# A change to a kernel

A Trainium2 kernel in Tile. Each change is traced through the code before it is run; then its result is given, and at the end why.

## The inputs

From the reference program:

~~~python
D_MODEL = 1024
BATCH = 1
SEQ = 512
DEPTH = 1
CHUNK = 64
HEAD_DIM = 64
D_RWKV = 512
D_ATT = 512
D_MIX = D_RWKV + D_ATT
N_RWKV_HEADS = D_RWKV // HEAD_DIM
N_ATT_HEADS = D_ATT // HEAD_DIM
LORA_W = 64
LORA_A = 64
N_LEFT_CHUNKS = 8
BAND = (N_LEFT_CHUNKS + 1) * CHUNK
REL_CLIP = 128
N_REL = CHUNK + REL_CLIP
RMS_EPS = 1e-6
GN_EPS = 64e-5
D_SHIFT = 4 * D_RWKV + LORA_W + LORA_A
D_IN = D_SHIFT + 4 * D_ATT
D_MIX_2 = D_MODEL
SSD_WIDTH = D_MIX_2 // 2
SSD_HEAD_DIM = 64
SSD_HEADS = SSD_WIDTH // SSD_HEAD_DIM
SSD_GROUPS = 2
SSD_STATE = 128
SSD_CONV = 4
SSD_CHUNK = 128
ATTN_WIDTH = D_MIX_2 // 4
ATTN_HEAD_DIM = 64
ATTN_HEADS = ATTN_WIDTH // ATTN_HEAD_DIM
ATTN_BLOCK = 128
CONV_WIDTH = D_MIX_2 - SSD_WIDTH - ATTN_WIDTH
CONV_KERNEL = 31
XBC_WIDTH = SSD_WIDTH + 2 * SSD_GROUPS * SSD_STATE
D_IN_2 = SSD_WIDTH + XBC_WIDTH + SSD_HEADS + 3 * ATTN_WIDTH + ATTN_HEADS + 2 * CONV_WIDTH
N_EXPERT_GROUPS = 4
EXPERTS_PER_GROUP = 8
TOP_K = 2
D_EXPERT = 512
def setup_inputs(seed=0):
    out = dict(first_inputs(seed))
    for name, value in second_inputs(seed + 1).items():
        if name != "x":
            out[name + "_2"] = value
    return out
def setup_inputs(seed=0):
    import zlib
    import numpy as np
    out = dict(_drawn_inputs(seed))
    spreads = {}
    factors = {'b_ada': 3.905,
     'w2': 4.417,
     'k_k': 8.0,
     'k_a': 5.31,
     'lnx_g': 4.336,
     'lnx_b': 8.0,
     'q_norm_g': 8.0,
     'k_norm_g': 8.0,
     'rel_bias': 5.151,
     'norm_mix_g_2': 6.496,
     'ssd_conv_b_2': 7.637,
     'ssd_d_2': 200.0,
     'ssd_norm_g_2': 7.919,
     'fox_f_bias_2': 3.531,
     'fox_norm_g_2': 8.0,
     'cm_conv_b_2': 8.0,
     'cm_ln_g_2': 8.0,
     'cm_ln_b_2': 8.0,
     'norm_ffn_g_2': 5.35,
     'b_router_group_2': 8.0,
     'b_router_expert_2': 8.0,
     'final_norm_g_2': 22.637}
    for name, (base, spread) in spreads.items():
        noise = np.random.default_rng([zlib.crc32(name.encode()), seed]).standard_normal(out[name].shape)
        drawn = base * np.exp(spread * noise) if base else spread * noise
        out[name] = jnp.asarray(drawn.astype(out[name].dtype))
    for name, factor in factors.items():
        out[name] = (out[name] * factor).astype(out[name].dtype)
    return out
~~~

## The kernel

This version passes the check below. Parts that the changes do not touch are left out, as marked.

~~~python
from contextlib import ExitStack, contextmanager
from heapq import heappop, heappush
import numpy as np
import concourse.bacc as bacc
import concourse.bass as bass
import concourse.tile as tile
from concourse import mybir
from concourse.bass_utils import run_bass_kernel_spmd
F32 = mybir.dt.float32
F32R = mybir.dt.float32r
I32 = mybir.dt.int32
AF = mybir.ActivationFunctionType
ALU = mybir.AluOpType
AX = mybir.AxisListType
PSUM = bass.MemoryType.PSUM
NT = 4
NEG = -3.0e38
KD = 8
# ... lines 19 to 61 left out
def pack_inputs(i):
# ... lines 63 to 94 left out
    tiles = lambda w: np.ascontiguousarray(w.reshape(8, 128, -1, 128).transpose(2, 1, 0, 3))
# ... lines 96 to 101 left out
    a["wout2"] = tiles(i["w_out_2"][0])
# ... lines 103 to 120 left out
    for q, (_, v) in enumerate(CONSTS):
        a[f"const{q}"] = v
    a["iota"] = np.ascontiguousarray(np.broadcast_to(np.arange(1024, dtype=np.float32), (128, 1024)))
    wrt = np.concatenate([i["w_router_group_2"][0], i["w_router_expert_2"][0]], axis=1)
    a["wr"] = np.ascontiguousarray(wrt.reshape(8, 128, 36).transpose(1, 0, 2).reshape(128, 288))
    wx = np.empty((32, 12, 128, 1024), np.float32)
    for u, n in enumerate(("w_gate_2", "w_up_2")):
# ... lines 128 to 133 left out
class View:
# ... lines 135 to 142 left out
    def rearrange(self, *a, **k):
        return View(self.ap.rearrange(*a, **k), self.inst)
    def unsqueeze(self, *a):
        return View(self.ap.unsqueeze(*a), self.inst)
    def to_broadcast(self, *a):
        return View(self.ap.to_broadcast(*a), self.inst)
# ... lines 149 to 163 left out
        self.rec, self.name = rec, name
    def __getattr__(self, op):
        return lambda *a, **k: self.rec.add(self.name, op, a, k)
class Recorder:
    ACT_SETS = ({"Exp", "Tanh", "Square", "Copy", "Identity"}, {"Ln", "Exp", "Square", "Copy", "Identity"})
    def __init__(self, tc, areas, banks, where=None):
        self.tc, self.nc = tc, tc.nc
# ... lines 171 to 176 stand in the diff
        self.tensor, self.vector, self.scalar, self.gpsimd, self.sync = (
            Engine(self, n) for n in ("tensor", "vector", "scalar", "gpsimd", "sync"))
    def tile(self, shape, dtype, name="", space="sb", area=None):
        n = 1
        for s in shape[1:]:
            n *= s
        inst = len(self.insts)
        at = self.where[inst] if self.where else 0
        if space == "ps":
            ap = self.banks[at][:shape[0], :n]
            self.insts.append(("ps", n, name, at))
        else:
            area = area or ("r" if dtype == F32R else "i" if dtype == I32 else "f")
            ap = self.areas[area][:shape[0], at:at + n]
            self.insts.append((area, n, name, at))
        if len(shape) == 3:
            ap = ap.rearrange("p (a b) -> p a b", b=shape[2])
        elif len(shape) == 4:
            ap = ap.rearrange("p (a b c) -> p a b c", b=shape[2], c=shape[3])
        return View(ap, inst)
    def load(self, eng, view, top, after=None):
        reg = ("reg", len(self.ops))
        self.add(eng, "values_load", (), {"in_": view, "top": top, "reg": reg, "after": after})
        return reg
    def scatter(self, dram, idx, src, top):
        self.add("gpsimd", "dma_scatter", (dram,), {"in_": src, "idx": idx, "top": top})
    def gather(self, dst, dram, idx):
        self.add("gpsimd", "dma_gather", (dst,), {"in_": dram, "idx": idx})
    def dram(self, ap, name):
        self.insts.append(("d", 0, name, 0))
        return View(ap, len(self.insts) - 1)
    def dram_out(self, ap):
        return self.dram(ap, "out")
    def keep(self, shared):
        self.tail = []
        def walk(v):
            if isinstance(v, View):
                self.tail.append(v)
            elif isinstance(v, dict):
# ... lines 216 to 221 left out
    def adopt(self, shared):
# ... lines 223 to 226 left out
        if isinstance(shared, dict):
# ... lines 228 to 231 left out
    def add(self, eng, op, a, k):
        reads, writes = [], []
        for i, v in enumerate(a):
# ... lines 235 to 241 left out
        if self.joined is not None:
            self.joined.append(len(self.ops))
        if self.ranked:
            self.ranks[len(self.ops)] = len(self.ranks)
        self.ops.append((eng, op, a, k, reads, writes))
    @contextmanager
    def together(self):
        self.joined = []
        yield
        for i in self.joined:
            self.groups[i] = self.joined
        self.joined = None
# ... lines 254 to 258 left out
    def flex(self, *forms):
        eng, op, a, k = forms[0]
        self.add(eng, op, a, k)
        if len(forms) > 1:
            self.forms[len(self.ops) - 1] = [(e, o, aa, kk) + self.ops[-1][4:] for e, o, aa, kk in forms]
    def copy(self, out, in_, scale=None):
        on = ("scalar", "vector")
        f = {"scalar": ("activation", (out, in_, AF.Copy), {} if scale is None else {"scale": scale}),
             "vector": ("tensor_copy", (out, in_), {}) if scale is None else ("tensor_scalar", (out, in_, scale, None, ALU.mult), {}),
             "gpsimd": ("tensor_copy", (out, in_), {}) if scale is None else ("tensor_scalar", (out, in_, scale, None, ALU.mult), {})}
        self.flex(*[(e,) + f[e] for e in on])
    def tt(self, out, a, b, op):
        self.vector.tensor_tensor(out, a, b, op)
    def arrange(self, times=None, far=0, areas=None, fresh=True):
        count = len(self.insts)
        if times is None:
            a, b, far, close = range(len(self.ops)), range(len(self.ops)), FAR, CLOSE
        else:
            (a, b), close = times, min(far, CLOSE_T)
        born, dies, begin, end = [None] * count, [-1] * count, [0.0] * count, [0.0] * count
        for i, o in enumerate(self.ops):
            for v in o[4] + o[5]:
                k = v.inst
                if born[k] is None:
                    born[k], begin[k] = i, a[i]
                dies[k], end[k] = i, max(end[k], b[i])
# ... lines 285 to 291 stand in the diff
            todo = [k for k in range(count) if self.insts[k][0] == area and born[k] is not None and k not in self.adopted]
            long = lambda k: dies[k] - born[k] > LONG
            home_of = [(home[3], home[3] + home[1], born[k], dies[k], begin[k], end[k]) for k, home in self.adopted.items() if home[0] == area]
            first = {}
            def rank(k):
                n = self.insts[k][1]
                c, v = (0, -n) if long(k) else (1, -n) if n >= BIG else (2, born[k])
# ... lines 299 to 301 left out
            def spot(k, q):
                n, f, l, tf, tl = self.insts[k][1], born[k], dies[k], begin[k], end[k]
# ... lines 304 to 316 left out
            def fit():
                m = len(home_of)
                for k in sorted(todo, key=rank):
# ... lines 320 to 324 left out
            if fresh:
                for _ in range(TRIES):
# ... lines 327 to 333 left out
            for q, k in enumerate(todo):
                n = self.insts[k][1]
                box[m + q] = where[k], where[k] + n, born[k], dies[k], begin[k], end[k]
            for _ in range(AGAIN):
                for q, k in enumerate(todo):
# ... lines 339 to 342 left out
    def cost(self, o, warm=True):
# ... lines 344 to 349 left out
        if eng == "tensor":
            passes, m, n, _ = self.mm(o)
# ... lines 352 to 383 left out
    def mm(o):
        if o[1] == "transpose":
            v = o[4][0].ap
            return 1, v.shape[0], 2 * v.shape[0], v.shape[0]
        l, r = o[3]["lhsT"].ap, o[3]["rhs"].ap
        m = n = 1
        for s in l.shape[1:]:
            m *= s
        for s in r.shape[1:]:
            n *= s
        if "float32r" in str(r.dtype):
            return 1, m, n, l.shape[0]
        return 2, m, 2 * n, l.shape[0]
    def shape(self, o):
        _, m, _, rows = self.mm(o)
        size = lambda v: 32 if v <= 32 else 64 if v <= 64 else 128
        return size(rows), size(m)
    def pieces(self, v):
# ... lines 402 to 407 left out
        row = (self.banks[0] if a == "ps" else self.areas[a]).shape[1]
# ... lines 409 to 421 left out
    def depend(self):
        ops, grp = self.ops, self.groups
# ... lines 424 to 440 left out
        for j, o in enumerate(ops):
            preds = {}
            if o[0] == "tensor":
                key = o[5][0].inst
# ... lines 445 to 448 left out
            wr = [x for v in o[5] for x in self.pieces(v)]
# ... lines 450 to 498 left out
        for _ in range(n):
# ... lines 500 to 514 left out
    def schedule(self, need=None):
        ops, grp = self.ops, self.groups
# ... lines 517 to 551 left out
        for k, (a, m, _, _) in enumerate(self.insts):
            if a == "ps" and (first[k] is not None or k in self.adopted):
                lo = 0 if k in self.adopted else first[k]
                hi = n if k in self.adopted or span[k] >= 1 << 30 else first[k] + span[k]
# ... lines 556 to 580 left out
        def seek(k, now):
# ... lines 582 to 586 left out
            key = (a, m, how)
# ... lines 588 to 655 left out
        order = []
# ... lines 657 to 676 left out
        while len(order) < n:
# ... lines 678 to 699 left out
            if e == "scalar" and aset is not None:
                keep = [i for i in cand if self.op(i, e)[1] != "activation" or self.func(self.op(i, e)) in aset]
# ... lines 702 to 705 left out
            if e == "tensor" and shape is not None:
                keep = [i for i in cand if self.shape(ops[i]) == shape]
# ... lines 708 to 721 left out
            for i in grp.get(i, (i,)):
# ... lines 723 to 744 left out
                end = free[e] = t + c
                self.start[i] = t
                if self.kind(i) == "dma":
                    dma_free = max(dma_free, t + 1700) + self.dbytes(i) / RATE
                    end = dma_free
# ... lines 750 to 768 left out
        self.order = order
# ... lines 770 to 772 left out
        self.ops = [self.ops[i] for i in perm]
# ... lines 774 to 776 left out
        self.at = {j: new[i] for j, i in self.at.items()}
        self.ranks = {new[i]: r for i, r in self.ranks.items()}
    def keys(self, lead):
        key = list(self.start)
# ... lines 781 to 784 left out
    def best(self, rounds):
        kept, need = None, None
        for r in range(rounds + 1):
            places = self.schedule(need)
# ... lines 789 to 792 left out
        self.makespan, places, self.order, self.start, self.fin, self.chosen = kept
        return places
    def follow(self, other):
        self.order, self.makespan, self.start, self.fin = other.order, other.makespan, other.start, other.fin
# ... lines 797 to 840 left out
TAIL2 = 3
BIAS = {"vector": 1.6}
PRE, MOREW = 14, "g" * 8 + "f" * 8
AHEAD = 1.5
AHEAD_FROM = 30
LASTN = 1
# ... lines 847 to 850 left out
Y2_ORDER = (6, 7, 0, 1, 2, 3, 4, 5)
# ... lines 852 to 854 left out
ITER = 4
# ... lines 856 to 858 left out
NEXP = 32
WIN = 96
# ... lines 861 to 873 left out
def trace(R, T, off, dbg=None, stop=None):
    def mmps(name="mm", tag="mm", bufs=2, shape=(128, 512)):
        return R.tile(list(shape), F32, name, "ps")
    C = {}
# ... lines 878 to 900 left out
    nhalf = R.tile([128, 8], F32, "nhalf")
    R.gpsimd.memset(nhalf, -0.5)
    th = R.tile([128, 16], F32, "th")
    R.scalar.activation(th, cc, AF.Tanh, scale=0.5)
# ... lines 905 to 914 left out
                R.tensor.matmul(p[32 * j:32 * j + 32], lhsT=C["ident"][0:2, bias[j // 2]:bias[j // 2] + 1].to_broadcast([2, 32]),
                                rhs=rows[:, 512 * (j % 2):512 * (j % 2) + 512], start=True, stop=False, tile_position=(0, 32 * j))
# ... lines 917 to 934 left out
            R.tensor.transpose(p[:, 128 * m:128 * m + 128], r[:, 128 * m:128 * m + 128], C["ident"])
# ... lines 936 to 945 left out
    H = [mat("hhi"), mat("hlo")]
    ALL = slice(0, 512)
    HALF = (slice(0, 256), slice(256, 512))
    def split_h(k, src, G, SH, rx, ts=ALL):
        h = R.tile([128, ts.stop - ts.start], F32, "hf")
        hi, lo = H[0][k][:, ts], H[1][k][:, ts]
        R.vector.scalar_tensor_tensor(h, src[:, ts], G, rx, ALU.mult, ALU.mult)
        R.scalar.activation(hi, h, AF.Identity, bias=SH)
# ... lines 954 to 957 left out
        R.tensor.matmul(p, lhsT=C["ones"], rhs=tot, start=True, stop=True)
# ... lines 959 to 961 left out
        R.scalar.activation(o, o, AF.Exp, scale=-0.5)
        return o
    quads = R.tile([128, 1], F32, "quads")
    R.vector.tensor_reduce(quads, C["ident"].rearrange("p (q r) -> p q r", r=32)[:, :, 0], AX.X, ALU.add)
    tot = None
    for k in range(KD):
# ... lines 968 to 971 left out
        tot = sq
# ... lines 973 to 993 left out
    def wsplit(src, n=1024, raw=None):
        if raw is None:
            raw = load([128, n], src, "wraw")
        hi = R.tile([128, n], F32R, "whi")
        R.copy(hi, raw)
        lo = R.tile([128, n], F32R, "wlo")
        R.tt(lo, raw, hi.bitcast(F32), ALU.subtract)
        return hi, lo
    def proj_k(p, hi, lo, k, ks=range(KD), first=0, ts=ALL):
        a, b = (t[:, 128 * (k - first):128 * (k - first) + 128] for t in (hi, lo))
        R.tensor.matmul(p, lhsT=a, rhs=H[0][k][:, ts], start=(k == ks[0]), stop=False)
        R.tensor.matmul(p, lhsT=a, rhs=H[1][k][:, ts], start=False, stop=False)
        R.tensor.matmul(p, lhsT=b, rhs=H[0][k][:, ts], start=False, stop=(k == ks[-1]))
    def proj_c(src, ks=range(KD)):
        hi, lo = wsplit(src)
# ... lines 1009 to 1045 left out
        R.scalar.activation(o, p, AF.Copy, scale=om[:, j:j + 1])
# ... lines 1047 to 1050 left out
    def head_sums(p, sq):
        hi, lo = R.tile([128, 512], F32R, "sqh"), R.tile([128, 512], F32R, "sql")
        R.copy(hi, sq)
        R.tt(lo, sq, hi.bitcast(F32), ALU.subtract)
        R.tensor.matmul(p, lhsT=bdr, rhs=hi, start=True, stop=False)
        R.tensor.matmul(p, lhsT=bdr, rhs=lo, start=False, stop=True)
# ... lines 1057 to 1080 left out
    HS = (slice(0, 64), slice(64, 128))
# ... lines 1082 to 1092 left out
            R.tensor.transpose(p[:, 128 * q:128 * q + 128], src[:, 2 * q:2 * q + 2].rearrange("p c n -> p (c n)"), C["ident"])
        v = p[:, 0:64 * NC].rearrange("p (q h n) -> p q h n", h=2, n=64)
        return [(h, g, v[HS[g], :, h]) for h in range(2) for g in range(2)]
    def rwkv_unit(lane, pr, half, kx, kk, vx, rx, gx, st_):
# ... lines 1097 to 1099 left out
        ts = slice(W * half, W * half + W)
        kx, kk, vx, rx, gx = (v3(t[:, ts]) for t in (kx, kk, vx, rx, gx))
        mm = R.tensor.matmul
        p = rps("pz")[:, :W]
        mm(p, lhsT=wa2[0:64, cs_], rhs=tw[:, ts], start=True, stop=True)
        sth = t256("sth")
        R.scalar.activation(sth, v3(p), AF.Tanh, scale=0.5, bias=hw0[:, c1])
# ... lines 1107 to 1116 left out
        R.scalar.activation(Ei, cm, AF.Exp, scale=-1.0)
# ... lines 1118 to 1122 left out
        mm(p, lhsT=wa2[64:128, cs_], rhs=wa[64:128, ts], start=True, stop=True)
        ath = t256("ath")
        R.scalar.activation(ath, v3(p), AF.Tanh, scale=0.5, bias=ha0[:, c1])
# ... lines 1126 to 1154 left out
            R.tensor.transpose(pt[:, 128 * c:128 * c + 128], BK[:, c], C["ident"])
# ... lines 1156 to 1194 left out
            R.tensor.transpose(flat(pf), fl(Tm), C["ident"])
# ... lines 1196 to 1244 left out
        Y = view(rps("py"), 64)
        for o, whole, w in ((p, True, slice(128, 192)), (Y, False, slice(64, 128))):
# ... lines 1247 to 1252 left out
        S = st_[0] if st_ else None
# ... lines 1254 to 1257 left out
        S2 = R.tile([128, 64], F32, "S")
# ... lines 1259 to 1288 left out
        mm(p, lhsT=C["bd"], rhs=fl(rk), start=True, stop=True)
# ... lines 1290 to 1292 left out
        R.scalar.activation(gth, gx, AF.Tanh, scale=0.5)
# ... lines 1294 to 1308 left out
        R.scalar.activation(kk, kx, AF.Square, scale=Pc["k_k"][:, c1])
# ... lines 1310 to 1313 left out
        R.scalar.activation(kk, kk, AF.Exp, scale=-0.5)
# ... lines 1315 to 1333 left out
    def qk_norm(j, g, name):
# ... lines 1335 to 1339 left out
        ps = mmps("pss")
# ... lines 1341 to 1343 left out
        R.scalar.activation(sq, sq, AF.Exp, scale=-0.5)
# ... lines 1345 to 1359 left out
    def scores(parts, h, qt, n):
        Q, K, L = parts
        ts = slice(128 * qt, 128 * qt + 128)
        S = mmps("S")[:, :n]
        R.tensor.matmul(S, lhsT=Q[h][:, ts], rhs=K[h][:, :n], start=True, stop=False)
        R.tensor.matmul(S, lhsT=Q[h][:, ts], rhs=L[h][:, :n], start=False, stop=True)
# ... lines 1366 to 1369 left out
        R.vector.tensor_tensor_reduce(P_, S, bias, 1.0, NEG, ALU.add, ALU.max, accum_out=mx)
        R.vector.tensor_scalar(mx, mx, -1.0, None, ALU.mult)
        sm = R.tile([128, 1], F32, "sm")
        R.scalar.activation(P_, P_, AF.Exp, bias=mx, accum_out=sm)
# ... lines 1374 to 1379 left out
            R.tensor.transpose(pt[:, 128 * c:128 * c + 128], src[:, 128 * c:128 * c + 128], C["ident"])
# ... lines 1381 to 1396 left out
        R.scalar.activation(sg, p, AF.Tanh, scale=0.5)
# ... lines 1398 to 1425 left out
        for _ in att_stream():
# ... lines 1427 to 1430 left out
    Yd = R.dram(T["yscr"], "Yd")
# ... lines 1432 to 1435 left out
    A = {}
    def ada_stream():
        r = yield from ada(0, 2048, [0, 1])
        A["g"] = R.tile([128, 16], F32, "G1")
# ... lines 1440 to 1471 left out
    def token_product(lhi, llo, tiles, n, done, ts=(range(NT),)):
        ps = [mmps("tp")[:, :n] for _ in range(NT)]
        parts = [(wsplit(src, nk * n), nk) for src, nk in tiles] if len(ts) > 1 else [(src, nk) for src, nk in tiles]
        for some in ts:
            k = 0
            for w, nk in parts:
                hi, lo = w if len(ts) > 1 else wsplit(w, nk * n)
# ... lines 1479 to 1488 left out
    def spread(r, j, name, n=2):
        o = R.tile([128, 512 * n], F32, name)
        for q in range(n):
            p = mmps("sp")
            R.tensor.matmul(p, lhsT=C["ident"][0:r.shape[0], 32 * (j + q):32 * (j + q) + 1].to_broadcast([r.shape[0], 128]), rhs=r, start=True, stop=True)
            R.copy(o[:, 512 * q:512 * q + 512], p)
        return o
    def out_product(yk, ks, w, gate, x, done, tail):
        H[:] = [mat("yhi"), mat("ylo")]
        for k in ks:
            split(H[0][k], H[1][k], yk[k])
        src = lambda m: w[m].rearrange("p k c -> p (k c)")
        def add(m, p, ts):
            R.vector.scalar_tensor_tensor(x[m][:, ts], p[:, ts], gate[:, m:m + 1], x[m][:, ts], ALU.mult, ALU.add)
            done(m, ts)
        for m in range(KD - tail):
            add(m, proj_c(src(m), ks), ALL)
        last = range(KD - tail, KD)
        parts = {m: (mmps(), *wsplit(src(m))) for m in last}
        for ts in HALF:
            for m in last:
                p, hi, lo = parts[m]
                for k in ks:
                    proj_k(p[:, ts], hi, lo, k, ks, ts=ts)
        for ts in HALF:
            for m in last:
                add(m, parts[m][0], ts)
    vec = load([128, 64], T["vec"], "vec")
    wr = R.tile([128, 8, 36], F32, "wr")
    R.sync.dma_start(wr.rearrange("p k c -> p (k c)"), T["wr"])
    G3, SH3 = A["f"]
    p = mmps("lgb")[:, :36]
    for k in range(KD):
        R.tensor.matmul(p, lhsT=SH3[:, k:k + 1].to_broadcast([128, 128]), rhs=wr[:, k], start=(k == 0), stop=(k == KD - 1))
    lgb = R.tile([128, 36], F32, "lgb")
    R.tt(lgb, p, vec[:, 28:64], ALU.add)
    R.tt(wr, wr, G3.unsqueeze(2).to_broadcast([128, 8, 36]), ALU.mult)
    x1 = []
    for m in range(KD):
        x1.append(R.tile([128, 512], F32, "x1"))
        R.sync.dma_start(x1[m], T["xt"][m])
    tot = [None, None]
    def squares(m, ts):
        sq = R.tile([128, ts.stop - ts.start], F32, "xsq")
        R.scalar.activation(sq, x1[m][:, ts], AF.Square)
        if ts != ALL:
            h = HALF.index(ts)
            R.tt(sq, sq, tot[h], ALU.add)
            tot[h] = sq
        else:
            if m:
                R.tt(sq, sq, whole[0], ALU.add)
            whole[0] = sq
            tot[:] = [sq[:, h] for h in HALF]
    whole = [None]
# ... lines 1544 to 1552 left out
    for ts, part in zip(HALF, tot):
# ... lines 1554 to 1560 left out
    y2 = [y2s[:, k] for k in range(4)] + [y2f[:, k] for k in range(2)] + y2c
# ... lines 1562 to 1572 left out
    sp = R.tile([128, NT, 12], F32, "sp")
    R.vector.scalar_tensor_tensor(sp, arg, -1.0, arg, ALU.mult, ALU.min)
    R.scalar.activation(sp, sp, AF.Exp)
    R.scalar.activation(sp, sp, AF.Ln, bias=1.0)
# ... lines 1577 to 1599 left out
        R.scalar.activation(u, p, AF.Identity, scale=cw4[:, j, 3:4], bias=cb4[:, j:j + 1])
# ... lines 1601 to 1611 left out
        R.scalar.activation(zs, p, AF.Tanh, scale=0.5)
# ... lines 1613 to 1633 left out
                R.tensor.transpose(pt[:, 128 * j:128 * j + 128], xc[j][:, ts], C["ident"])
# ... lines 1635 to 1641 left out
                R.tensor.transpose(pt[:, 128 * g:128 * g + 128], Bc[g][:, ts], C["ident"])
# ... lines 1643 to 1696 left out
            pt = mmps("yt")
            for j in range(4):
                R.tensor.transpose(pt[:, 128 * j:128 * j + 128], yc[:, 128 * j:128 * j + 128], C["ident"])
# ... lines 1700 to 1718 left out
        R.tensor.transpose(pt, cum, C["ident"])
# ... lines 1720 to 1726 left out
                R.tensor.matmul(p[:, 128 * t:128 * t + 128], lhsT=C["ident"][0:16, r:r + 1].to_broadcast([16, 128]), rhs=cT, start=True, stop=True)
# ... lines 1728 to 1755 left out
            pt = mmps("yt")[:, 0:256]
            for j in range(2):
                R.tensor.transpose(pt[:, 128 * j:128 * j + 128], o[:, 128 * j:128 * j + 128], C["ident"])
# ... lines 1759 to 1761 left out
    def cnv_stream():
# ... lines 1763 to 1788 left out
        for j in range(2):
            R.tensor.matmul(p, lhsT=C["ones"], rhs=vs[j], start=(j == 0), stop=(j == 1))
# ... lines 1791 to 1798 left out
        for j in range(2):
            R.tensor.matmul(p, lhsT=C["ones"], rhs=sq[j], start=(j == 0), stop=(j == 1))
# ... lines 1801 to 1803 left out
        R.scalar.activation(rv, rv, AF.Exp, scale=-0.5)
        for j in range(2):
# ... lines 1806 to 1809 left out
            R.tt(y2[6 + j], sq[j], vs[j], ALU.mult)
        yield
    three = [ssd_stream(), fox_stream(), cnv_stream()]
    run([(three[i], w, 1) for i, w in B_ORDER])
    if stop == "y2":
        for k in range(KD):
            dbg("y2", (k, slice(None)), y2[k])
        return
    loaded = []
# ... lines 1819 to 1850 stand in the diff
        for t in range(NT):
            p = mmps("tr")
            for k in range(4):
                R.tensor.transpose(p[:, 128 * k:128 * k + 128], x1[4 * h + k][:, 128 * t:128 * t + 128], C["ident"])
            R.copy(xs_[t][:, 512 * h:512 * h + 512], p)
    for t in range(NT):
# ... lines 1857 to 1882 stand in the diff
        m = t_([NT], name + "m")
        R.vector.tensor_reduce(m, v, AX.X, ALU.max)
        e = t_([NT, n], name + "e")
        R.tt(e, v, m.unsqueeze(2).to_broadcast([128, NT, n]), ALU.is_equal)
        R.tt(e, e, C["desc"][:, 8 - n:].unsqueeze(1).to_broadcast([128, NT, n]), ALU.mult)
        mm = t_([NT], name + "mm")
        R.vector.tensor_reduce(mm, e, AX.X, ALU.max)
        o = t_([NT, n], name + "o")
        R.tt(o, e, mm.unsqueeze(2).to_broadcast([128, NT, n]), ALU.is_equal)
        return m, o
    lgg = lg[:, :, 0:4]
    gm, og = first_max(lgg, 4, "g")
    ge = t_([NT, 4], "ge")
    R.tt(ge, lgg, gm.unsqueeze(2).to_broadcast([128, NT, 4]), ALU.subtract)
# ... lines 1897 to 1902 left out
    og4 = og.unsqueeze(3).to_broadcast([128, NT, 4, 8])
    R.tt(v4(e4), v4(lg[:, :, 4:36]), og4, ALU.mult)
# ... lines 1905 to 1910 left out
    wts = t_([2, NT], "wts")
# ... lines 1912 to 1917 left out
    R.tt(wts[:, 0], den, pg, ALU.mult)
    R.tt(wts[:, 1], wts[:, 0], ex, ALU.mult)
    OH = []
    for o in (o1, o2):
        oh = t_([NT, 32], "oh")
        R.tt(v4(oh), og4, o.unsqueeze(2).to_broadcast([128, NT, 4, 8]), ALU.mult)
# ... lines 1924 to 1931 left out
    R.tensor.matmul(prk[:, 0:128], lhsT=C["tris"], rhs=As.rearrange("p t e -> p (t e)"), start=True, stop=False)
    R.tensor.matmul(prk[:, 32:128], lhsT=C["ones"], rhs=Ac[:, 0:3].rearrange("p t e -> p (t e)"), start=False, stop=True)
    R.tensor.matmul(prk[:, 128:160], lhsT=C["ones"], rhs=Ac[:, 3], start=True, stop=True)
    cnt = t_([32], "cnt")
    R.vector.tensor_copy(cnt, prk[:, 128:160])
    one32 = t_([32], "one32")
    R.gpsimd.memset(one32, 1.0)
    st0 = t_([32], "st0")
    R.vector.tensor_tensor_scan(st0, one32, cnt, 0.0, ALU.mult, ALU.add)
    R.tt(st0, st0, cnt, ALU.subtract)
    posm = t_([NT, 32], "posm")
    R.tt(posm, prk[:, 0:128].rearrange("p (t e) -> p t e", t=4), st0.unsqueeze(1).to_broadcast([128, NT, 32]), ALU.add)
    pos = t_([2, NT], "pos")
    for j in range(2):
        R.tt(OH[j], OH[j], posm, ALU.mult)
        R.vector.tensor_reduce(pos[:, j], OH[j], AX.X, ALU.add)
    posi = t_([2 * NT], "posi", I32)
    R.vector.tensor_copy(posi, pos.rearrange("p j t -> p (j t)"))
    rel = []
    for e in range(NEXP - LASTN, NEXP):
        rel.append(t_([2, NT], "rel"))
        R.vector.tensor_scalar(rel[-1], pos, st0[:, e:e + 1], None, ALU.subtract)
        if e < NEXP - 1:
            far = t_([2, NT], "far")
            R.vector.tensor_scalar(far, rel[-1], cnt[:, e:e + 1], 4096.0, ALU.is_ge, ALU.mult)
            R.tt(rel[-1], rel[-1], far, ALU.add)
    sti = t_([32], "sti", I32)
    R.vector.tensor_copy(sti, st0)
    def slot_table(start, count, n, name, parts):
        o = t_([n], name)
        place = C["slot" if parts == 1 else f"place{parts}"].to_broadcast([128, n])
        R.tt(o, place, count, ALU.is_ge)
        R.vector.scalar_tensor_tensor(o, o, 4096.0, start, ALU.mult, ALU.add)
        R.tt(o, o, place, ALU.add)
        oi = t_([n], name + "i", I32)
        if parts == 1:
            R.vector.tensor_copy(oi, o)
        else:
# ... lines 1970 to 1976 stand in the diff
        R.vector.scalar_tensor_tensor(xw, cnt, c + 0.5, xw, ALU.is_ge, ALU.add)
    xin = t_([32], "xin")
    R.vector.tensor_tensor_scan(xin, one32, xw, 0.0, ALU.mult, ALU.add)
    xex = t_([32], "xex")
    R.tt(xex, xin, xw, ALU.subtract)
    wide = lambda v: v.unsqueeze(1).to_broadcast([128, MORE, 32])
    ix = C["iota"][:, 0:MORE]
    iw = ix.unsqueeze(2).to_broadcast([128, MORE, 32])
# ... lines 1985 to 1994 left out
    R.vector.tensor_scalar(off1, xex, -float(WIN), float(WIN), ALU.mult, ALU.add)
    iwin = t_([MORE], "iwin")
    R.vector.tensor_scalar(iwin, ix, float(WIN), None, ALU.mult)
    tmp = t_([32], "xtmp")
    R.tt(tmp, st0, off1, ALU.add)
# ... lines 2000 to 2002 left out
    R.tt(tmp, cnt, off1, ALU.subtract)
# ... lines 2004 to 2006 left out
    R.vector.tensor_copy(xei[:, 0:MORE], pick(C["iota"][:, 0:32], "xe"))
# ... lines 2008 to 2010 left out
    slx = [slot_table(xst, xct, MORE, "slx", n) for n in (2, 4)]
    io = R.tile([128, 1024], F32, "io")
    R.sync.dma_start(io, T["iota"])
    hs = R.tile([128, KD, 1024 + WIN], F32, "hs", area="g")
    R.gpsimd.memset(hs[:, :, 1024:], 0.0)
    tid = R.tile([128, NT, 2], F32, "tid")
    for t in range(NT):
        R.vector.tensor_scalar(tid[:, t], C["slot"].to_broadcast([128, 2]), 128.0 * t, None, ALU.add)
# ... lines 2019 to 2033 stand in the diff
            xr = R.tile([128, 1024], F32, "xr")
            R.gather(xr, Xd, tok[:, g:g + 1])
            for h in range(2):
                p = mmps("hs")
                for k in range(4):
                    R.tensor.transpose(p[:, 128 * k:128 * k + 128], xr[:, 512 * h + 128 * k:512 * h + 128 * k + 128], C["ident"])
                for k in range(4 * h, 4 * h + 4):
                    o, i = hs[:, k, lo + 128 * g:lo + 128 * g + 128], p[:, 128 * k - 512 * h:128 * k - 512 * h + 128]
                    gk, sk = G3[:, k:k + 1], SH3[:, k:k + 1]
                    R.flex(("scalar", "activation", (o, i, AF.Identity), {"scale": gk, "bias": sk}),
                           ("vector", "tensor_scalar", (o, i, gk, sk, ALU.mult, ALU.add), {}))
    g2, g4 = R.tile([128, 512], F32, "gf2"), R.tile([128, 256], F32, "gf4")
    for q in range(2):
        p = mmps("sp")
        R.tensor.matmul(p, lhsT=C["ident"][0:64, 32 * q:32 * q + 1].to_broadcast([64, 128]), rhs=S["gf"], start=True, stop=True)
        R.copy(g2[HS[q]], p[HS[q]])
        for n in range(2):
# ... lines 2051 to 2062 stand in the diff
    places = {}
# ... lines 2064 to 2077 stand in the diff
        next(work[e])
        if h and e not in lasts:
            for _ in work[e]:
                pass
    total, rows = [], []
    for t in range(NT):
# ... lines 2084 to 2103 stand in the diff
            R.tt(a[:, c], a[:, c], p, ALU.add)
        last_norm(R, T, t, a, b, fg, nhalf)
    return dict(C=C, hs=hs, xei=xei, slx=slx, Yd=Yd, xs=xs_, posi=posi, wts=wts, g2=g2, g4=g4, fg=fg, nhalf=nhalf)
class Rings:
    def __init__(self, R, loaded, more):
        self.R, self.ring, self.at = R, list(loaded) + [None] * len(more), len(loaded)
        self.area = [None] * len(loaded) + list(more)
    def load(self, src):
        i = self.at % len(self.ring)
        self.at += 1
        if self.ring[i] is None:
            self.ring[i] = self.R.tile([128, 1024], F32, "xraw", area=self.area[i])
        self.R.sync.dma_start(self.ring[i], src)
        return self.ring[i]
def expert_code(R, C, hs, Yd, rings, g2, g4):
    bank = lambda name: R.tile([128, 512], F32, name, "ps")
    window = lambda ap, v: ap[:, :, bass.ds(v, WIN)]
    up, gate = slice(0, 64), slice(64, 128)
# ... lines 2122 to 2129 stand in the diff
            R.scalar.activation(hw, rows, AF.Copy)
        else:
            R.scalar.activation(hw, rows.dyn(R.load("scalar", start, top, after=last[0]), window), AF.Copy)
            last[0] = len(R.ops) - 1
        p, p4 = bank("pg"), bank("pg4")[:, 0:256]
        for q in range(0, 8, 2):
            g, u = piece(q), piece(q + 1)
            for kk in range(2):
                k, c = q + kk, 512 * kk
                with R.together():
                    for o, w in ((up, u), (gate, g)):
                        mm(p[o], lhsT=hw[:, k, 0:64], rhs=w[:, c:c + 512], start=(k == 0), stop=(k == KD - 1), tile_position=(0, o.start))
            for kk in range(2):
                k = q + kk
                with R.together():
                    for n, o in enumerate(quarters):
                        c = 512 * kk + 256 * (n % 2)
                        mm(p4[o], lhsT=hw[:, k, 64:96], rhs=(u, g)[n // 2][:, c:c + 256], start=(k == 0), stop=(k == KD - 1), tile_position=(0, o.start))
        pt = bank("pt")[:, 0:384]
        for src, n, at in ((p, 512, 0), (p4, 256, 256)):
            hid = R.tile([128, n], F32, "hid")
            R.scalar.activation(hid[gate], src[gate], AF.Tanh, scale=0.5)
            R.vector.scalar_tensor_tensor(hid[up], hid[gate], 1.0, src[gate], ALU.add, ALU.mult)
            R.vector.scalar_tensor_tensor(hid[up], hid[up], 0.5, src[up], ALU.mult, ALU.mult)
            for k in range(n // 128):
                R.tensor.transpose(pt[:, at + 64 * k:at + 64 * k + 64], hid[up, 128 * k:128 * k + 128], C["ident"][0:64, 0:64])
        d = R.tile([128, 384], F32, "d")
# ... lines 2157 to 2177 stand in the diff
            for k in (pair, pair + 1):
                with R.together():
                    for n, o in enumerate((up, gate)):
                        mm(py[o], lhsT=part(k)[0], rhs=w[k - pair][:, 512 * n:512 * n + 512], start=(k == 0), stop=(k == 3), tile_position=(0, o.start))
            for k in (pair, pair + 1):
                with R.together():
                    for n, o in enumerate(quarters):
                        mm(py4[o], lhsT=part(k)[1], rhs=w[k - pair][:, 256 * n:256 * n + 256], start=(k == 0), stop=(k == 3), tile_position=(0, o.start))
        yield
# ... lines 2187 to 2193 stand in the diff
def overflow(R, T, S):
    at = lambda ap, i: ap[:, bass.ds(i, 1)]
    xei, slx = S["xei"], S["slx"]
    one = R.tile([128, 3], I32, "one")
    R.vector.tensor_copy(one[:, 0:1], xei[:, MORE:2 * MORE].dyn("i", at))
    for n in range(2):
        R.vector.tensor_copy(one[:, n + 1:n + 2], slx[n].dyn("i", at))
    e = R.load("sync", xei[0:1, 0:MORE].dyn("i", at), 31)
    rings = Rings(R, [], "g" * 8 + "f" * 4)
    piece = lambda q: rings.load(Lazy(e, lambda v: T["wx"][bass.ds(v, 1), q].rearrange("e p c -> (e p) c")))
    for _ in expert_code(R, S["C"], S["hs"], S["Yd"], rings, S["g2"], S["g4"])(piece, one[0:1, 0:1], [one[:, 1:2], one[:, 2:3]]):
        pass
def finish(R, T, S):
    for t in range(NT):
        a, b = R.tile([128, 1024], F32, "ya", area="g"), R.tile([128, 1024], F32, "yb", area="g")
        R.gather(a, S["Yd"], S["posi"][:, t:t + 1])
        R.gather(b, S["Yd"], S["posi"][:, NT + t:NT + t + 1])
        R.vector.scalar_tensor_tensor(a, a, S["wts"][:, 0, t:t + 1], S["xs"][t], ALU.mult, ALU.add)
        R.vector.scalar_tensor_tensor(a, b, S["wts"][:, 1, t:t + 1], a, ALU.mult, ALU.add)
        last_norm(R, T, t, a, b, S["fg"], S["nhalf"])
def last_norm(R, T, t, a, b, fg, nhalf):
    ss = R.tile([128, 1], F32, "ss")
    R.scalar.activation(b, a, AF.Square, accum_out=ss)
    R.vector.tensor_scalar(ss, ss, 1.0 / 1024, 1e-6, ALU.mult, ALU.add)
    rs = R.tile([128, 1], F32, "rs")
    R.gpsimd.tensor_tensor(rs, ss, nhalf[:, :1], ALU.pow)
    o = R.dram_out(T["out"][128 * t:128 * t + 128])
    for h in range(0, 1024, 512):
        c = slice(h, h + 512)
        R.vector.scalar_tensor_tensor(a[:, c], a[:, c], rs, fg[:, c], ALU.mult, ALU.mult)
        R.sync.dma_start(o[:, c], a[:, c])
def build(tc, T, off, dbg=None, stop=None):
    nc = tc.nc
    with ExitStack() as st:
        pool = st.enter_context(tc.tile_pool(name="sb", bufs=1))
        psum = st.enter_context(tc.tile_pool(name="psum", bufs=1, space=PSUM))
        dpool = st.enter_context(tc.tile_pool(name="dr", bufs=1, space=bass.MemoryType.DRAM))
        st.enter_context(tc.manual_schedule())
        T = dict(T)
        T["yscr"] = dpool.tile([1024, 1024], F32, name="yscr")[:]
# ... lines 2234 to 2237 left out
        banks = [psum.tile([128, 512], F32, name=f"ps{i}", tag=f"ps{i}") for i in range(8)]
        def phase(body, kept=None, vals=None):
            def record(where, perm=None):
                R = Recorder(tc, areas, banks, where)
                S = body(R, R.adopt(kept))
                R.keep(S)
                R.at = {i: i for i in range(len(R.ops))}
                if perm is not None:
                    R.permute(perm)
                return R, S
            def replace(R, where, perm, lead, far):
                key = R.keys(lead)
                order = sorted(R.order, key=lambda i: key[i])
                for area in list(areas):
# ... lines 2252 to 2259 left out
                    else:
                        if area == "f":
                            key, order = R.start, R.order
# ... lines 2263 to 2265 left out
            R, S = record(None)
            where, perm, plan = R.arrange(), None, None
            for step in (None,) + ROUNDS:
                if step:
                    where, perm = replace(*plan[:3], *step)
                R, S = record(where, perm)
                ps = R.best(ITER)
                if plan is None or R.makespan < plan[0].makespan:
                    plan = R, where, perm, [p if t[0] == "ps" else w for p, w, t in zip(ps, where, R.insts)]
            R, S = record(plan[3], plan[2])
# ... lines 2276 to 2279 left out
        R1, S = phase(lambda R, _: trace(R, T, off, (lambda *a: dbg(R, *a)) if dbg else None, stop))
# ... lines 2281 to 2283 left out
        R1, S = phase(lambda R, S: moe(R, T, S), S)
# ... lines 2285 to 2292 left out
def kernel(**inputs):
    a, off = pack_inputs(inputs)
    nc = bacc.Bacc("TRN2", target_bir_lowering=False, num_devices=1)
    T = {}
    feed = {}
    for k, v in a.items():
        v = np.ascontiguousarray(v)
        n = f"in_{k}_dram"
        T[k] = nc.dram_tensor(n, v.shape, mybir.dt.from_np(v.dtype), kind="ExternalInput").ap()
# ... lines 2302 to 2308 left out
~~~

## The check

Each version is built for the chip and then run in the instruction-level simulator with its race detector on. The run must end, and the outputs must be finite and agree with the reference within bounds. A version can fail by a data race, a semaphore race, a deadlock, NaN or inf, wrong values, a read of memory that it has not written, or a refusal by the build. The simulator fills memory that was never written with NaN and refuses most reads of bytes that still belong to an earlier tile. Tile gives a tile its slot at its first write; tiles of one tag take their slots in the order in which the code first writes them, while other ready work may be reordered; a deadlock over slots is found when the kernel is built. The race detector takes semaphore waits and drains, with what follows from them, as order. Queue order serves between TensorE's matmuls and transposes, except in the row-tile case below; on another engine it does not order a compute instruction's write after an earlier compute instruction's read, whatever the distance. It also counts as data races, when nothing orders them, two engines on one PSUM bank and 32-partition quadrant, reads included; two matmuls from different row tiles of one tiling mode into one bank and quadrant; and two Pool instructions in which different Q7 cores both read or both write the same 16 partitions, the cores being counted from each operand's start partition. A wait on an engine's compute instruction covers its earlier compute instructions. Most reads of SBUF or PSUM bytes last written under another tensor's name are refused, padding included.

## Change 1, to the kernel above

~~~diff
--- before.py
+++ after.py
@@ -171,6 +171,7 @@
         self.areas, self.banks, self.where = areas, banks, where
         self.ops, self.insts = [], []
         self.adopted, self.tail, self.vals = {}, [], None
+        self.once = False
         self.forms = {}
         self.groups, self.joined = {}, None
         self.ranks, self.ranked = {}, False
@@ -285,7 +286,9 @@
         for v in self.tail:
             dies[v.inst], end[v.inst] = len(self.ops), 1e12
         for k in self.adopted:
-            born[k], dies[k], begin[k], end[k] = 0, len(self.ops), 0.0, 1e12
+            born[k], begin[k] = 0, 0.0
+            if not self.once:
+                dies[k], end[k] = len(self.ops), 1e12
         where = list(self.where) if self.where else [0] * count
         for area in areas or self.areas:
             width = self.areas[area].shape[1]
@@ -1819,32 +1822,46 @@
     for p in expert_pieces()[1][:PRE]:
         loaded.append(R.tile([128, 1024], F32, "xraw"))
         R.sync.dma_start(loaded[-1], T["wx"][p])
-    plg = [mmps("lg")[0:36, 0:256] for _ in HALF]
-    def to_router(m, ts):
-        squares(m, ts)
-        for h, part in enumerate(HALF):
-            if ts in (ALL, part):
-                R.tensor.matmul(plg[h], lhsT=wr[:, m], rhs=x1[m][:, part], start=(m == 0), stop=(m == KD - 1))
-    out_product(y2, Y2_ORDER, T["wout2"], A["g"][:, 8:], x1, to_router, TAIL2)
+    out_product(y2, Y2_ORDER, T["wout2"], A["g"][:, 8:], x1, squares, TAIL2)
     if stop == "x2":
         for m in range(KD):
             dbg("x2", (m, slice(None)), x1[m])
         return
+    keep = ("ident", "ones", "desc", "iota", "slot", "place2", "part2", "place4", "part4", "tris")
+    return dict(C={k: C[k] for k in keep}, loaded=loaded, x1=x1, tot=tot, wr=wr, lgb=lgb, G3=G3, SH3=SH3, gf=A["gf"][0:64], nhalf=nhalf)
+def expert_pieces():
+    order = sorted([(e, h) for e in range(NEXP) for h in range(2)], key=lambda x: x[0] + (AHEAD if x[1] and x[0] >= AHEAD_FROM else 0.5 * x[1]))
+    return order, [(e, q) for e, h in order for q in (range(8, 12) if h else range(8))]
+def moe(R, T, S):
+    R.once = True
+    C, x1, tot, G3, SH3, nhalf = (S[k] for k in ("C", "x1", "tot", "G3", "SH3", "nhalf"))
+    HS = (slice(0, 64), slice(64, 128))
+    order, pieces = expert_pieces()
+    rings = Rings(R, S["loaded"], MOREW)
+    Yd = R.dram(T["yscr"], "Yd")
+    def mmps(name):
+        return R.tile([128, 512], F32, name, "ps")
     prs = mmps("rs")
     for t in range(NT):
         R.tensor.matmul(prs[:, t:t + 1], lhsT=tot[t // 2][:, 128 * (t % 2):128 * (t % 2) + 128], rhs=C["ones"][:, 0:1], start=True, stop=True)
     rs = R.tile([128, NT], F32, "rs")
     R.vector.tensor_scalar(rs, prs[:, 0:NT], 1.0 / 1024, 1e-6, ALU.mult, ALU.add)
     R.gpsimd.tensor_tensor(rs, rs, nhalf[:, :NT], ALU.pow)
+    plg = mmps("lg")[:, 0:256]
+    HALF = (slice(0, 256), slice(256, 512))
+    for m in range(KD):
+        with R.together():
+            for h, ts in enumerate(HALF):
+                R.tensor.matmul(plg[64 * h:64 * h + 36], lhsT=S["wr"][:, m], rhs=x1[m][:, ts], start=(m == 0), stop=(m == KD - 1), tile_position=(0, 64 * h))
     lgT = R.tile([36, 512], F32, "lgT")
     for h, ts in enumerate(HALF):
-        R.copy(lgT[:, ts], plg[h])
+        R.copy(lgT[:, ts], plg[64 * h:64 * h + 36])
     p = mmps("lgt")[:, 0:36 * NT]
     for t in range(NT):
         R.tensor.transpose(p[:, 36 * t:36 * t + 36], lgT[:, 128 * t:128 * t + 128], C["ident"][0:36, 0:36])
     lg = R.tile([128, NT, 36], F32, "lg")
     R.tt(lg, p.rearrange("p (t e) -> p t e", t=NT), rs.unsqueeze(2).to_broadcast([128, NT, 36]), ALU.mult)
-    R.tt(lg, lg, lgb.unsqueeze(1).to_broadcast([128, NT, 36]), ALU.add)
+    R.tt(lg, lg, S["lgb"].unsqueeze(1).to_broadcast([128, NT, 36]), ALU.add)
     Xd = R.dram(T["xscr"], "Xd")
     xs_ = [R.tile([128, 1024], F32, "x2") for _ in range(NT)]
     for h in range(2):
@@ -1857,26 +1874,6 @@
         xn = R.tile([128, 1024], F32, "xn")
         R.copy(xn, xs_[t], rs[:, t:t + 1])
         R.sync.dma_start(Xd[128 * t:128 * t + 128], xn)
-    keep = ("ident", "ones", "desc", "iota", "slot", "place2", "part2", "place4", "part4", "tris")
-    return dict(C={k: C[k] for k in keep}, loaded=loaded, lg=lg, xs=xs_, Xd=Xd, G3=G3, SH3=SH3, gf=A["gf"][0:64], nhalf=nhalf)
-def expert_pieces():
-    order = sorted([(e, h) for e in range(NEXP) for h in range(2)], key=lambda x: x[0] + (AHEAD if x[1] and x[0] >= AHEAD_FROM else 0.5 * x[1]))
-    return order, [(e, q) for e, h in order for q in (range(8, 12) if h else range(8))]
-def moe(R, T, S):
-    C, lg, xs_, Xd, G3, SH3, nhalf = (S[k] for k in ("C", "lg", "xs", "Xd", "G3", "SH3", "nhalf"))
-    HS = (slice(0, 64), slice(64, 128))
-    order, pieces = expert_pieces()
-    rings = Rings(R, S["loaded"], MOREW)
-    Yd = R.dram(T["yscr"], "Yd")
-    def mmps(name):
-        return R.tile([128, 512], F32, name, "ps")
-    def spread(r, name):
-        o = R.tile([128, 1024], F32, name)
-        for q in range(2):
-            p = mmps("sp")
-            R.tensor.matmul(p, lhsT=C["ident"][0:64, 32 * q:32 * q + 1].to_broadcast([64, 128]), rhs=r, start=True, stop=True)
-            R.copy(o[:, 512 * q:512 * q + 512], p)
-        return o
     def t_(shape, name, dt=F32):
         return R.tile([128] + shape, dt, name)
     def first_max(v, n, name):
@@ -1970,7 +1967,6 @@
             R.vector.tensor_scalar(oi, o, float(parts), C[f"part{parts}"], ALU.mult, ALU.add)
         return oi
     sl2, sl4 = (slot_table(st0, cnt, 32, "sl", n) for n in (2, 4))
-    sl1 = slot_table(st0[:, NEXP - LASTN:], cnt[:, NEXP - LASTN:], LASTN, "sl", 1)
     xw = t_([32], "xw")
     R.vector.tensor_scalar(xw, cnt, WIN + 0.5, None, ALU.is_ge)
     for c in range(2 * WIN, 512, WIN):
@@ -2019,15 +2015,15 @@
     for lo, hi in ((0, 128), (128, 384), (384, 640), (640, 1024)):
         SS = []
         for t in range(NT):
-            for j in range(2):
-                a = R.tile([128, hi - lo], F32, "SS")
-                R.vector.tensor_scalar(a, io[:, lo:hi], pos[:, j, t:t + 1], None, ALU.is_equal)
-                SS.append(a)
+            a = R.tile([128, hi - lo], F32, "SS")
+            R.vector.tensor_scalar(a, io[:, lo:hi], pos[:, 0, t:t + 1], None, ALU.is_equal)
+            R.vector.scalar_tensor_tensor(a, io[:, lo:hi], pos[:, 1, t:t + 1], a, ALU.is_equal, ALU.add)
+            SS.append(a)
         n = (hi - lo) // 128
         p = mmps("tok")
         for g in range(n):
-            for q in range(2 * NT):
-                R.tensor.matmul(p[:, 2 * g:2 * g + 2], lhsT=SS[q][:, 128 * g:128 * g + 128], rhs=tid[:, q // 2], start=(q == 0), stop=(q == 2 * NT - 1))
+            for q in range(NT):
+                R.tensor.matmul(p[:, 2 * g:2 * g + 2], lhsT=SS[q][:, 128 * g:128 * g + 128], rhs=tid[:, q], start=(q == 0), stop=(q == NT - 1))
         tok = R.tile([128, n], I32, "tok")
         R.vector.tensor_copy(tok.unsqueeze(2), p[:, 0:2 * n].rearrange("p (g c) -> p g c", c=2)[:, :, 0:1])
         for g in range(n):
@@ -2051,12 +2047,10 @@
             o = slice(64 * q + 32 * n, 64 * q + 32 * n + 32)
             R.copy(g4[o], p[o, 256 * n:256 * n + 256])
     expert = expert_code(R, C, hs, Yd, rings, g2, g4)
-    plain = lambda: spread(S["gf"], "gfb")
     tiles = {p: t for p, t in zip(pieces, S["loaded"])}
     def piece(e, q):
         return tiles[e, q] if (e, q) in tiles else rings.load(T["wx"][e, q])
-    work = [expert(lambda q, e=e: piece(e, q), sti[0:1, e:e + 1] if e else None, [sl2[:, e:e + 1], sl4[:, e:e + 1]] if e < NEXP - LASTN else [sl1[0:WIN, e - NEXP + LASTN:e - NEXP + LASTN + 1]],
-                   min(512 * e, 1023), plain if e >= NEXP - LASTN else None) for e in range(NEXP)]
+    work = [expert(lambda q, e=e: piece(e, q), sti[0:1, e:e + 1] if e else None, [sl2[:, e:e + 1], sl4[:, e:e + 1]], min(512 * e, 1023)) for e in range(NEXP)]
     fg = R.tile([128, 1024], F32, "fg")
     R.sync.dma_start(fg, T["rows"][1:2].to_broadcast([128, 1024]))
     lasts = range(NEXP - LASTN, NEXP)
@@ -2064,14 +2058,18 @@
     def find_places():
         for t in range(NT):
             for q, e in enumerate(lasts):
-                m = [R.tile([128, WIN], F32, "sel") for _ in range(2)]
-                for j in range(2):
-                    R.vector.tensor_scalar(m[j], C["iota"][:, 0:WIN], rel[q][:, j, t:t + 1], wts[:, j, t:t + 1], ALU.is_equal, ALU.mult)
-                R.tt(m[0], m[0], m[1], ALU.add)
-                p = mmps("sel")[0:WIN, 0:128]
-                R.tensor.transpose(p, m[0], C["ident"])
-                places[e, t] = R.tile([WIN, 128], F32, "selt")
-                R.copy(places[e, t], p)
+                both = []
+                for n, w in ((2, 64), (4, 32)):
+                    m = [R.tile([128, n, w], F32, "sel") for _ in range(2)]
+                    slots = (C["iota"][:, 0:64] if n == 2 else C["iota"][:, 64:96]).unsqueeze(1).to_broadcast([128, n, w])
+                    for j in range(2):
+                        R.vector.tensor_scalar(m[j], slots, rel[q][:, j, t:t + 1], wts[:, j, t:t + 1], ALU.is_equal, ALU.mult)
+                    R.tt(m[0], m[0], m[1], ALU.add)
+                    p = mmps("sel")[:, 0:128]
+                    R.tensor.transpose(p, m[0].rearrange("p n w -> p (n w)"), C["ident"])
+                    both.append(R.tile([128, 128], F32, "selt"))
+                    R.copy(both[-1], p)
+                places[e, t] = both
     for e, h in order:
         if (e, h) == (SEL_AT, 0):
             find_places()
@@ -2084,20 +2082,23 @@
         a, b = R.tile([128, 1024], F32, "ya", area="g"), R.tile([128, 1024], F32, "yb", area="g")
         R.gather(a, Yd, posi[:, t:t + 1])
         R.gather(b, Yd, posi[:, NT + t:NT + t + 1])
-        R.copy(a, a, wts[:, 0, t:t + 1])
+        R.vector.scalar_tensor_tensor(a, a, wts[:, 0, t:t + 1], xs_[t], ALU.mult, ALU.add)
         R.vector.scalar_tensor_tensor(a, b, wts[:, 1, t:t + 1], a, ALU.mult, ALU.add)
         rows.append((a, b))
     HALVES = [slice(0, 512), slice(512, 1024)]
     for t in range(NT):
         total.append([mmps("sum") for c in HALVES])
-        for p, c in zip(total[t], HALVES):
-            R.tensor.matmul(p, lhsT=C["ident"], rhs=xs_[t][:, c], start=True, stop=False)
     for e in lasts:
-        ys = next(work[e])
+        ys, ys4 = next(work[e])
         next(work[e], None)
         for t in range(NT):
-            for p, c in zip(total[t], HALVES):
-                R.tensor.matmul(p, lhsT=places[e, t], rhs=ys[:, c], start=False, stop=(e == NEXP - 1))
+            at2, at4 = places[e, t]
+            for h in range(2):
+                r = slice(64 * h, 64 * h + 64)
+                R.tensor.matmul(total[t][h], lhsT=at2[r], rhs=ys[r], start=(e == lasts[0]), stop=False)
+            for g in range(4):
+                r, c = slice(32 * g, 32 * g + 32), slice(256 * (g % 2), 256 * (g % 2) + 256)
+                R.tensor.matmul(total[t][g // 2][:, c], lhsT=at4[r], rhs=ys4[r], start=False, stop=(g % 2 == 1 and e == NEXP - 1))
     for t in range(NT):
         a, b = rows[t]
         for p, c in zip(total[t], HALVES):
@@ -2122,8 +2123,7 @@
     quarters = [slice(32 * g, 32 * g + 32) for g in range(4)]
     mm = R.tensor.matmul
     last = [None]
-    def expert(piece, start, idx, top=1023, whole=None):
-        gfb = whole() if whole else None
+    def expert(piece, start, idx, top=1023):
         hw = R.tile([128, KD, WIN], F32, "hw")
         rows = hs[:, :, 0:top + WIN]
         if start is None:
@@ -2157,21 +2157,6 @@
         R.copy(d, pt)
         part = lambda k: (d[:, 64 * k:64 * k + 64], d[:, 256 + 64 * (k % 2) + 32 * (k // 2):288 + 64 * (k % 2) + 32 * (k // 2)])
         yield
-        if whole:
-            py = [bank("py")[0:WIN], bank("py")[0:WIN]]
-            for k in range(4):
-                w = piece(8 + k)
-                for n in range(2):
-                    with R.together():
-                        for o, l in zip((slice(0, 64), slice(64, WIN)), part(k)):
-                            mm(py[n][o], lhsT=l, rhs=w[:, 512 * n:512 * n + 512], start=(k == 0), stop=(k == 3), tile_position=(0, o.start))
-            yield
-            ys = R.tile([WIN, 1024], F32, "ysw")
-            for n in range(2):
-                R.tt(ys[:, 512 * n:512 * n + 512], py[n], gfb[0:WIN, 512 * n:512 * n + 512], ALU.mult)
-            yield ys
-            R.scatter(Yd, idx[0], ys, 1023)
-            return
         py, py4 = bank("py"), bank("py4")[:, 0:256]
         for pair in (0, 2):
             w = [piece(8 + k) for k in (pair, pair + 1)]
@@ -2187,7 +2172,7 @@
         ys, ys4 = R.tile([128, 512], F32, "ys"), R.tile([128, 256], F32, "ys4")
         R.tt(ys, py, g2, ALU.mult)
         R.tt(ys4, py4, g4, ALU.mult)
-        yield
+        yield ys, ys4
         R.scatter(Yd.rearrange("r (h c) -> (r h) c", h=2), idx[0], ys, 2047)
         R.scatter(Yd.rearrange("r (h c) -> (r h) c", h=4), idx[1], ys4, 4095)
     return expert
~~~

### Trace

1. Hunks in order.
- `self.once`: adopted tiles may die at their last use in `moe`.
- `trace` tail: `to_router` and `plg` leave; `x1`, `tot`, `wr`, `lgb` are adopted by `moe`.
- `moe` head: new `plg`, one PSUM bank `[:, 0:256]`, halves at partitions 0:36 and 64:100.
- The old `moe` head and `spread` are removed; `sl1` is removed.
- `SS`: 4 tiles instead of 8 per range, bank "tok".
- `work`: every expert uses `sl2`, `sl4`.
- `find_places`: two 128x128 `selt` tiles per `t`, bank "sel".
- Gather rows: `xs_[t]` is added on VectorE; the identity matmuls go.
- Final sum: matmuls on row slices into the banks `total[t][h]`.
- `expert`: the `whole` path is removed; it yields `ys, ys4`.

2. `once`. `born` stays 0 and `dies[k]` keeps the last op that touches the tile. Does a later phase need a tile that now dies early? `moe` returns `C`, `nhalf`, `hs`, `xs` and others, and `keep(S)` puts them in `tail`, whose loop sets `dies = len(self.ops)`; the adopted branch no longer overwrites that. `x1`, `tot`, `wr`, `lgb` die after the router and the transposes. All homes are slices of the area tensors, so reuse happens under one name. The placement code in `spot` and the ordering in `depend` are left out.

3. `plg`. lhsT `wr[:, m]` is [128, 36], rhs `x1[m][:, ts]` is [128, 256]. h=0 writes partitions 0..35 (quadrants 0, 1); h=1 writes 64..99 (quadrants 2, 3). At m=0 both carry `start=True`. Does the second clear the bits of the first? The Trainium skill, PSUM page, states that the clear covers the bank only on the quadrants written, so the groups are independent. Trips m=1..7 accumulate. Both have row position 0 and differ in column tile, 0 and 64, which match the output start partitions. `wr` was scaled by `G3` in `trace` before it is adopted, and `x1` is complete after `out_product`.

4. `R.copy(lgT[:, ts], plg[64*h:64*h+36])`. The two copies read quadrants 0-1 and 2-3, so two engines would not meet on one quadrant. For h=1 the single input starts at partition 64 and the output at 0; the passing code has `hid[up]` written from inputs at `gate`, for 64 partitions, and this one has 36. Both copies read bytes written in step 3.

5. `SS`. For token p of tile t, `a = (io == pos0) + (io == pos1)`. The two positions of a token belong to different experts, so they differ, and each slot has one token: each column holds one 1 over the four tiles. The product with `tid[:, q]` gives the token number. The groups g=0..n-1 follow one another in the bank, each closed before the next `start`. The in-place second op reads `a`, written one instruction earlier on VectorE, a dependency on a recorded view.

6. Expert 31 on the common path. `sl2[:, 31:32]` and `sl4[:, 31:32]` exist, as the tables have 32 columns. The driver for `lasts` calls `next` at h=0 (first `yield`), at h=1 (second), then `ys, ys4 = next(work[e])` meets the third, and `next(work[e], None)` issues the scatters. The count is three yields, as on the removed path. The gathers from `Yd` are recorded before these scatters as before.

7. Layouts. `ys` partition 64h+s holds slot s, columns 512h..512h+511. `ys4` partition 32g+s holds slot 64+s, columns 256g..256g+255. For n=2, `m[0]` is [128, 2, 64], flattened to 128 columns; after the transpose row 64h+s is the weight for slot s. For n=4, row 32g+s is slot 64+s. Both match. g=0,1 go to `total[t][0]` columns 0:256 and 256:512; g=2,3 go to `total[t][1]`. With `LASTN = 1`, `lasts[0]` is 31, so `start=True` on both h matmuls sets all 512 columns and the g matmuls add. `xs_[t]` is now added once, in `a`. The arithmetic is right.

8. Row tiles of the final sum for t=0. The Trainium skill, TensorE page, states that the row position follows the start partition of `lhsT` and `rhs`.
- h=0: K=64, rows 0:64, bank A = `total[0][0]`, all four quadrants (M=128).
- h=1: K=64, rows 64:128, bank B.
- g=0: K=32, rows 0:32, bank A, columns 0:256.
- g=1: K=32, rows 32:64, bank A, columns 256:512.
- g=2: K=32, rows 64:96, bank B, columns 0:256.
- g=3: K=32, rows 96:128, bank B, columns 256:512.
The h pair uses different banks. The h and g matmuls overlap in bytes but belong to different tiling modes, 64 rows against 32. The pair g=0, g=1 has one mode, 32x128, different row tiles 0 and 32, and the same bank and quadrants. So has g=2, g=3. The same holds for t=1, 2, 3: eight pairs.

9. Does anything order g=0 before g=1? They write disjoint columns of one `banks[i]` tile, so no data dependency joins them. Both wait on the same `at4` and `ys4`, and no drain or wait stands between them in the printed lines. Tile gives two TensorE instructions on one bank queue order only, and the check does not accept queue order across row tiles of one tiling mode. The Trainium skill, PSUM page, states that different row tiles must not access one bank at the same time and that software must synchronise them; disjoint columns do not help. The tensor branch of `depend` (`key = o[5][0].inst`) is left out; the printed lines add no completion wait. This pattern in one bank is new here. The pair is unordered on every schedule: a PSUM bank conflict.

10. Could the build refuse first? These matmuls give no `tile_position`. Operands `at2[r]`, `ys[r]` share their start partition, at 0 or 64, `at4[r]`, `ys4[r]` share theirs, at 0, 32, 64 or 96, and outputs start at 0, which is legal. The passing code has `lhsT=wa2[64:128, cs_], rhs=wa[64:128, ts]` without a position, so derivation works at 64; rows 96:128 without a position are not shown elsewhere. Banks: 8 "sum" tiles are live together, while `py`, `py4` of expert 31 must be read into `ys`, `ys4` first. The first write of `total` now comes after those reads, so the 8 banks suffice, with less pressure than before. SBUF changes are small: 8 `selt` of 512 B against 4, and `gfb`, `ysw` leave.

11. Weighing. The router, slot and layout changes close in steps 2 to 7. A refusal at row tile 96 or from placement is possible but not shown by the printed lines. The conflict of steps 8 and 9 is present in the code for every `t`, and the race detector counts it. The forecast is a data race between the matmuls g=0 and g=1 (or g=2 and g=3) into `total[t]`.

Verdict before the run: it fails with a data race (chance of passing: 17 in 100).

### Result

The version failed with a data race.

~~~text
PsumBankConflict: PSUM bank conflict (core 0): PE WRITE(ps2_72) and the earlier PE WRITE(ps2_72) both use PSUM bank 2, partitions 0-31, and nothing orders them: the earlier instruction is PE instruction #6199 and engine PE is only synchronized with PE instructions through #6196. PSUM collision: two Tensor Engine matmuls from different row tiles (stationary operands at SBUF partitions 0 and 32, tiling mode 32x128) write the same PSUM bank quadrant (partitions 0-127 and 0-127) without ordering. The PE array runs different row tiles of one tiling mode concurrently; on trn2 this is NRT error 1004 (PSUM_COLLISION) at 4 or more fp32 columns per matmul and silently wrong sums at 1-2 columns.
Prior Instruction I-9871 :  PE Matmult wait:S[DVE_49]>=1754 out=[dt.float32@ps2_72_set:[[512, 128], [1, 256]]] in=[dt.float32@areaf_67_set+31865:[[34816, 32], [1, 256]], dt.float32@areaf_67_set+33907:[[34816, 32], [1, 128]]] start_tensor_calc=False stop_tensor_calc=False tile_size=(32, 128) tile_position=(0, 0) 
Current Instruction I-9876 :  PE Matmult out=[dt.float32@ps2_72_set+256:[[512, 128], [1, 256]]] in=[dt.float32@areaf_67_set+1145977:[[34816, 32], [1, 256]], dt.float32@areaf_67_set+1148019:[[34816, 32], [1, 128]]] start_tensor_calc=False stop_tensor_calc=True tile_size=(32, 128) tile_position=(32, 0)  update:S[PE_49]+=5
~~~

## Trying a fix

Steps 8 and 9 found it: `PE WRITE(ps2_72)` twice, mode 32x128, stationary partitions 0 and 32, columns 0 and +256, are g=0 and g=1. Each bank needs one row tile per mode: `ys4` blocks, zero-padded to 512 columns, allow K=64 matmuls on the rows of `at2[r]`.

~~~diff
--- before.py
+++ after.py
@@ -2091,4 +2091,9 @@
     for e in lasts:
         ys, ys4 = next(work[e])
+        ysd = R.tile([128, 512], F32, "ysd")
+        R.gpsimd.memset(ysd, 0.0)
+        for g in range(4):
+            r, c = slice(32 * g, 32 * g + 32), slice(256 * (g % 2), 256 * (g % 2) + 256)
+            R.copy(ysd[r, c], ys4[r])
         next(work[e], None)
         for t in range(NT):
@@ -2097,7 +2102,5 @@
                 r = slice(64 * h, 64 * h + 64)
                 R.tensor.matmul(total[t][h], lhsT=at2[r], rhs=ys[r], start=(e == lasts[0]), stop=False)
-            for g in range(4):
-                r, c = slice(32 * g, 32 * g + 32), slice(256 * (g % 2), 256 * (g % 2) + 256)
-                R.tensor.matmul(total[t][g // 2][:, c], lhsT=at4[r], rhs=ys4[r], start=False, stop=(g % 2 == 1 and e == NEXP - 1))
+                R.tensor.matmul(total[t][h], lhsT=at4[r], rhs=ysd[r], start=False, stop=(e == NEXP - 1))
     for t in range(NT):
         a, b = rows[t]
~~~

Bank `total[t][0]` now receives only K=64 matmuls on rows 0:64 and `total[t][1]` only ones on rows 64:128, so no two row tiles share a bank. Zero columns keep each 32-row group out of the other half. The new risks are a 512-column tile to place, the partial copies over a Pool memset, and a later fault that the first one hid. Space was freed by `gfb` and `ysw`, so these weigh little. Chance of passing: 83 in 100.

The patched version passed the check.

The run confirms that the simulator accepts the padded form and that the outputs agree with the reference; the patched version was not run on a chip. The patch cures the fault: each bank of `total[t]` gets a single row tile, and no order is added. It gives up the separate 32-row matmuls, and adds a 512-column tile, a memset and four copies. One row tile per mode in a bank, which the try calls needed, is one cure: a semaphore wait that orders g=0 before g=1, and g=2 before g=3, would also meet the rule. No other printed place needs mending.

## Why change 1 failed

The deciding rule is in the message and in step 9: different row tiles of one tiling mode must not write one bank and quadrant unordered, whatever the columns. The removed sum was safe because `xs_[t]` with the full identity, and `places[e, t]` with `ys`, all started at partition 0. The message gives error 1004 on trn2 at 4 or more fp32 columns, and these matmuls write 256, so a chip would be harmed too (not run).

The trace in hindsight. Step 8 decided it by listing row tile and bank per matmul. Step 9 rested on the left-out tensor branch of `depend`; I-9876 shows no wait. Step 2 rested on left-out placement lines, and step 4 on a 64-partition precedent. Step 10's doubt is settled: the build accepted row tiles of 32 rows without `tile_position`. The pair g=2, g=3 was not reported, and the patched version removes it too. The repair leaves `once`, `plg` and `SS` untouched, so steps 2 to 5 hold in the simulator.

To carry over. When a change slices `lhsT` and `rhs` by partition into 32- or 64-row pieces, list the row tile, tiling mode and PSUM bank of each matmul. Two row tiles of one mode writing the same bank and quadrant conflict even on disjoint columns, unless a wait or a drain orders them.
